# A change to a kernel

A Trainium2 kernel in raw Bass. Each change is traced through the code before it is run; then its result is given, and at the end why.

## The inputs

From the reference program:

~~~python
D_MODEL = 1024
BATCH = 1
SEQ = 1024
DEPTH = 2
DEC_BATCH = 8
DEC_SEQ = 16
PAST_LEN = 256
CHUNK = 64
HGRN_BLOCK = 16
N_AB = (DEPTH + 1) // 2
N_C = DEPTH // 2
H_A = 8
HD_A = 64
W_A = H_A * HD_A
LORA_W = 64
LORA_A = 64
LORA_G = 128
A_COLS = 3 * W_A + LORA_W + LORA_A + LORA_G
A_SPLITS = (W_A, 2 * W_A, 3 * W_A, 3 * W_A + LORA_W, 3 * W_A + LORA_W + LORA_A)
LNX_EPS = 64e-5
H_B = 16
HD_B = 64
W_B = H_B * HD_B
G_B = 2
N_B = 128
CONV_W = 4
XBC = W_B + 2 * G_B * N_B
B_COLS = W_B + XBC + H_B
IN_AB = A_COLS + B_COLS
MIX_AB = W_A + W_B
H_C = 8
DK_C = 128
DV_C = 128
W_C = H_C * DK_C
IN_C = 4 * W_C
D_FF = -(-8 * D_MODEL // (3 * 256)) * 256
kernel_name = 'rwkv7_mamba2_hgrn2_streaming_encoder_step'
~~~

The reference program's inputs, by name, type and shape:

~~~text
x_prompt: float32 [1, 1024, 1024]
x_sample: float32 [8, 16, 1024]
state_rwkv: float32 [8, 1, 8, 64, 64]
state_rwkv_shift: float32 [8, 1, 1792]
state_ssm: float32 [8, 1, 16, 64, 128]
state_conv: float32 [8, 1, 3, 1536]
state_hgrn: float32 [8, 1, 8, 128, 128]
c_prompt: float32 [1, 1024]
c_sample: float32 [8, 1024]
norm_mix_w: float32 [2, 1024]
norm_ffn_w: float32 [2, 1024]
norm_out_w: float32 [1024]
ada_w: float32 [2, 1024, 6144]
ada_b: float32 [2, 6144]
w_in_ab: float32 [1, 1024, 4368]
w_out_ab: float32 [1, 1536, 1024]
mu_a: float32 [1, 1792]
w0: float32 [1, 512]
w2: float32 [1, 64, 512]
a0: float32 [1, 512]
a2: float32 [1, 64, 512]
g2: float32 [1, 128, 512]
k_k: float32 [1, 512]
k_a: float32 [1, 512]
r_k: float32 [1, 8, 64]
lnx_w: float32 [1, 512]
lnx_b: float32 [1, 512]
conv_w: float32 [1, 4, 1536]
conv_b: float32 [1, 1536]
dt_bias: float32 [1, 16]
a_log: float32 [1, 16]
d_skip: float32 [1, 16]
norm_b_w: float32 [1, 1024]
w_in_c: float32 [1, 1024, 4096]
w_out_c: float32 [1, 1024, 1024]
lb_param: float32 [1, 1024]
norm_c_w: float32 [1, 1024]
w_gate: float32 [2, 1024, 2816]
w_up: float32 [2, 1024, 2816]
w_down: float32 [2, 2816, 1024]
~~~

## The kernel

This version passes the check below. Parts that the changes do not touch are left out, as marked.

~~~python
import math
from contextlib import ExitStack, contextmanager
import concourse.bass as bass
from concourse import mybir
F32 = mybir.dt.float32
F32R = mybir.dt.float32r
ACT = mybir.ActivationFunctionType
ALU = mybir.AluOpType
ds = bass.ds
P = 128
D = 1024
KD = D // P
TP = 1024
NS, LS = 8, 16
T = TP + NS * LS
SHIFTS = 10
NT = T // P
NTP = TP // P
CH = 384
# ... lines 20 to 31 left out
A_COLS = 1792
NA = A_COLS // P
JR, JK, JV, JWA, JG = 0, 4, 8, 12, 13
JZ, JX, JB, JC = 14, 22, 30, 32
XBC = 1536
NXBC = XBC // P
HB = 16
IN_AB = 4368
NAB = IN_AB // P
IN_C = 4096
NC_ = IN_C // P
HALO = 3
# ... lines 44 to 52 left out
def bc(ap, axis, n):
    ap = ap.unsqueeze(axis)
    shape = list(ap.shape)
# ... lines 56 to 66 left out
    def sb(self, name, shape, dt=F32):
        return self.ctx.enter_context(self.nc.sbuf_tensor(f"{self.name}_{name}", shape, dt))
# ... lines 69 to 76 left out
def prologue(nc, g, A):
    KS = 2
    PER = KD // KS
    with Phase(nc, "pro") as ph:
# ... lines 81 to 94 left out
        (step, params_in, cond_in, states_in, silu_done, cond_T, params_T, conv_T, first_out, x_T, x_out,
         pm_zero, k_done, rows_out, turned, mod_done, summed, squared) = ph.sems(
            "step params_in cond_in states_in silu_done cond_T params_T conv_T first_out x_T x_out "
# ... lines 98 to 115 left out
        def _(act):
# ... lines 117 to 123 left out
            nc.scalar.activation(sc_rows[:, :], c_rows[:, :], ACT.Silu).then_inc(silu_done, 1)
# ... lines 125 to 170 left out
        def _(dve):
# ... lines 172 to 186 left out
            nc.vector.tensor_copy(g.shiftT[:, :, :], pq[:, 0, 256:256 + NA * NS].rearrange("p (k s) -> p k s", s=NS)
                                  ).then_inc(first_out, 1)
            dve.wait_ge(conv_T, 1)
            nc.vector.tensor_copy(g.convT[:, :, :], pq[:, 1, 0:NXBC * NS * 3].rearrange("p (k s) -> p k s", s=NS * 3))
# ... lines 191 to 203 left out
        def _(pe):
# ... lines 205 to 219 left out
            pe.wait_ge(silu_done, 1)
# ... lines 221 to 233 left out
            for j in range(NA):
                ins = turn(pq[:, 0, 256 + j * NS:256 + (j + 1) * NS], shift_rows[:, j * P:(j + 1) * P], g.ident[0:NS, 0:NS])
            ins.then_inc(params_T, 1)
            for j in range(NXBC):
# ... lines 238 to 274 left out
class Later:
# ... lines 276 to 319 left out
    def take_rows(self, act, slot):
        if slot not in self.ended:
            return
        quad = self.ended[slot]
        act.wait_ge(self.step_done, (quad + 1) * KD)
        if quad:
            act.wait_ge(self.turned, quad)
        self.nc.scalar.copy(self.rows, self.acc).then_inc(self.rows_out, 1)
# ... lines 328 to 337 left out
class Ring:
# ... lines 339 to 347 left out
    def load(self, sp, s, u, kt, src, at, cols=P):
# ... lines 349 to 353 left out
        sp.dma_start(self.raw[:, u, 0:kt, 0:cols], src[:, :, ds(at, cols)]).then_inc(self.raw_in[u], 16)
# ... lines 355 to 365 left out
    def split_step(self, pool, s, u, kt, cols=P, by_half=False, others=False):
        nc = self.nc
        raw, wH, wL = (t[:, u, 0:kt, 0:cols] for t in (self.raw, self.wH, self.wL))
# ... lines 369 to 391 left out
    def multiply(self, pe, s, u, kt, xH, xL, before=None, rows=P, wide=False, by_half=False, ks=None, passed=None):
# ... lines 393 to 399 left out
        def parts(k, low):
            if before:
                before(k, low)
            if by_half and k == kt // 2 and not low:
# ... lines 404 to 407 left out
    def products(self, u, kt, ks, chunks, xH, xL, before=None, rows=P, wide=False, passed=None):
        def product(w, x, k, c):
            n = CH + (SHIFTS if wide and c == NCH - 1 else 0)
# ... lines 411 to 449 left out
def project_gates(nc, g, weights):
    n_pairs = NC_ // 2
    QUERY, FORGET, VALUE, GATE = range(4)
# ... lines 453 to 459 left out
    def kind(j, u):
        return ((FORGET, VALUE) if half <= j < half + HC else (QUERY, GATE))[u]
    with Phase(nc, "in_c") as ph:
# ... lines 463 to 483 left out
        def _(sp):
# ... lines 485 to 489 left out
            def to_pT(row, ap, signal):
                sp.dma_start(g.pT[row * P:(row + 1) * P, HALO:HALO + T], ap).then_inc(signal, 16)
# ... lines 492 to 508 left out
            for j in range(n_pairs):
# ... lines 510 to 515 left out
                if j == half + HC + 1:
# ... lines 517 to 519 left out
                    sp.dma_start(g.late_first[:, :, :],
                                 g.pT[3 * HC * P:5 * HC * P, HALO:HALO + P].rearrange("(j p) c -> p j c", p=P)
# ... lines 522 to 580 left out
        def _(act):
# ... lines 582 to 606 left out
            for j in range(1, n_pairs):
# ... lines 608 to 631 left out
                m.act_group(act, j, lambda act, j: room_free(act, 0, j), meanwhile)
# ... lines 633 to 636 left out
        def _(dve):
# ... lines 638 to 661 left out
            for j in range(1, n_pairs):
                if kind(j - 1, 1) == GATE:
# ... lines 664 to 676 left out
class GatedAdd:
# ... lines 678 to 681 left out
    def vector(self, dve, s, u, first, before, last):
# ... lines 683 to 685 left out
        two = 2 * CH
        for lo, hi, part, m in ((0, two, acc[:, u, 0:2, 0:CH], CH),
                                (two, TP, acc[:, u, 2:3, 0:TP - two], TP - two)):
# ... lines 689 to 695 left out
        nc.vector.tensor_tensor(self.tmp[:, u, :].rearrange("p (s t) -> p s t", t=LS),
                                acc[:, u, 2, TP - two:CH].rearrange("p (s t) -> p s t", t=LS),
# ... lines 698 to 709 left out
def mixer_out(nc, g, weights, parts, gate, name, following, states_out, x_in, room=None):
    parked = g.hidden
    kt = max(parts)
    with Phase(nc, name) as ph:
# ... lines 714 to 721 left out
        for i, n in enumerate(parts):
            table.append((sum(parts[:i]), n, i * half))
# ... lines 724 to 748 left out
        def _(pe):
            for k0, n, first in table:
                def before(k, low):
                    pe.wait_ge(lo_done if low else hi_done, k0 + k + 1)
# ... lines 753 to 799 left out
SLOTS = 4
B11, B21, T1, T2, B22, T3, T4 = range(7)
BX, BY, BZ, BV, BFAR1, BFAR2, BSUM = range(7)
class Mixed:
    def __init__(self, nc, g, ph, layer, which, groups, out1, out2, room, room2, tail=True, rstd=None, ms=None):
# ... lines 805 to 811 stand in the diff
        self.rstd = ph.sb("rstd", [P, T]) if rstd is None else rstd
        by_k = lambda ap: ap[:, 0:KD * NS * LS].rearrange("p (k c) -> p k c", c=NS * LS)
        self.ms = by_k(self.rstd if ms is None else ms)
        self.bias = ph.sb("bias", [P, 2, SHIFTS])
        self.acc = ph.ps("acc", [P, 8, BANK])
# ... lines 817 to 844 left out
    def low(self, pool, slot, src, hi, n, lo):
# ... lines 846 to 863 left out
    def samples_high(self, act):
        copy, at = self.nc.scalar.copy, CH - NS * LS
        act.wait_ge(self.ms_step, 1)
        copy(self.hH[:, :, at:CH], self.ms).then_inc(self.ms_step, 1)
        for a, n in ((CH, SEQS), (CH + SEQS, SHIFTS - SEQS)):
            copy(self.hH[:, :, a:a + n], self.sh[:, :, 0:n]).then_inc(self.ms_step, 1)
    def pool_first(self, pool):
        low, S = self.low, self.S
        pool.wait_ge(self.first_in, self.first)
        low(pool, 2, self.A11, self.a11_hi, 1, self.a11_lo)
        low(pool, 3, self.A12, self.a12_hi, 1, self.a12_lo)
        self.sums(pool, 0)
        low(pool, 0, self.A22, self.a22_hi, 1, self.a22_lo)
        low(pool, 1, self.A21, self.a21_hi, 1, self.a21_lo)
        low(pool, 2, S[:, 0], self.s1_hi, 1, self.s1_lo)
        low(pool, 3, S[:, 1], self.s2_hi, 1, self.s2_lo)
        self.differences(pool, 0)
        low(pool, 2, S[:, 1], self.s4_hi, 1, self.s4_lo)
        low(pool, 1, S[:, 0], self.s3_hi, 1, self.s3_lo)
    def pool_group(self, pool, j, meanwhile=None):
        low, S = self.low, self.S
        pool.wait_ge(self.raw1_in, 16 * j)
        low(pool, 2, self.A11, self.a11_hi, j + 1, self.a11_lo)
        if meanwhile:
            meanwhile()
        low(pool, 3, self.A12, self.a12_hi, j + 1, self.a12_lo)
        self.sums(pool, j)
        low(pool, 0, S[:, 0], self.s1_hi, j + 1, self.s1_lo)
        low(pool, 1, S[:, 1], self.s2_hi, j + 1, self.s2_lo)
        self.differences(pool, j)
        low(pool, 2, S[:, 1], self.s4_hi, j + 1, self.s4_lo)
        low(pool, 3, self.A22, self.a22_hi, j + 1, self.a22_lo)
        low(pool, 0, S[:, 0], self.s3_hi, j + 1, self.s3_lo)
        low(pool, 1, self.A21, self.a21_hi, j + 1, self.a21_lo)
    def product(self, slot, bank, x, start=True, stop=True, n=CH, before=None):
        for k in range(HALF):
            if before:
                before(k)
            for w, lows in ((self.WH, (0, 1)), (self.WL, (0,))):
                for low in lows:
                    ins = self.nc.tensor.matmul(self.acc[:, bank, 0:n], w[:, slot, k, :], x(low, k),
                                                start=start and k == 0 and w is self.WH and low == 0,
                                                stop=stop and k == HALF - 1 and w is self.WL, skip_group_check=True)
        return ins
    def mixed(self, slot, bank, which, **more):
        return self.product(slot, bank, lambda low, k: (self.BH, self.BL)[low][:, which, k, :], **more)
    def far(self, slot, bank, half, first, before=None):
        return self.product(slot, bank, lambda low, k: (self.hH, self.hL)[low][:, half * HALF + k, 0:CH + SHIFTS],
                            start=first, stop=not first, n=CH + SHIFTS, before=before)
# ... lines 913 to 922 left out
    def pe_first(self, pe):
        mixed, far = self.mixed, self.far
# ... lines 925 to 927 left out
        mixed(3, BY, B21, before=lambda k: pe.wait_ge(self.b_lo, HALF + k + 1)).then_inc(self.p2_mm, 1)
        pe.wait_ge(self.samples_ready, 1)
        far(2, BFAR1, 0, True, before=lambda k: pe.wait_ge(self.h_lo, k + 1)).then_inc(self.far1a_mm, 1)
        far(3, BFAR1, 1, False, before=lambda k: pe.wait_ge(self.h_lo, HALF + k + 1)).then_inc(self.far1_mm, 1)
        pe.wait_ge(self.a22_lo, 1)
        far(0, BFAR2, 1, True).then_inc(self.far2b_mm, 1)
        pe.wait_ge(self.a21_lo, 1)
        far(1, BFAR2, 0, False).then_inc(self.far2_mm, 1)
        self.token_sums(pe, 0)
        pe.wait_ge(self.s1_lo, 1)
        mixed(2, BZ, T1, before=lambda k: pe.wait_ge(self.t_lo, k // 2 + 1)).then_inc(self.p5_mm, 1)
# ... lines 939 to 944 left out
        mixed(2, BV, B22, before=lambda k: pe.wait_ge(self.b_lo, 2 * HALF + k + 1)).then_inc(self.p3_mm, 1)
        pe.wait_ge(self.c11_done, 1)
        mixed(0, BY, T4, before=lambda k: pe.wait_ge(self.t_lo, 5 + k // 2)).then_inc(self.p4_mm, 1)
# ... lines 948 to 950 left out
    def pe_group(self, pe, j, between=lambda n: None):
        mixed, far = self.mixed, self.far
        pe.wait_ge(self.a11_lo, j + 1)
        pe.wait_ge(self.far1_out, j)
        far(2, BFAR1, 0, True).then_inc(self.far1a_mm, 1)
# ... lines 956 to 958 left out
        far(3, BFAR1, 1, False).then_inc(self.far1_mm, 1)
# ... lines 960 to 974 left out
        far(3, BFAR2, 1, True).then_inc(self.far2b_mm, 1)
# ... lines 976 to 981 left out
        far(1, BFAR2, 0, False).then_inc(self.far2_mm, 1)
# ... lines 983 to 1004 left out
    def act_first(self, act):
        nc, g, high, S = self.nc, self.g, self.high, self.S
        def far_high(first):
            for k in range(first, first + HALF):
                self.scaled(self.hH[:, k, 0:TP - 2 * CH], g.xT[:, k, 2 * CH:TP], k, self.h_hi)
# ... lines 1010 to 1068 left out
    def act_group(self, act, j, free1, after_s2=None, after_s4=None, at_end=None):
        high, S = self.high, self.S
        act.wait_ge(self.p7_mm, j)
        act.wait_ge(self.s1_set, j + 1)
        high(0, S[:, 0], self.s1_hi)
        act.wait_ge(self.far2_mm, j)
        act.wait_ge(self.s2_set, j + 1)
        high(1, S[:, 1], self.s2_hi)
        if after_s2:
            after_s2()
        free1(act, j)
        self.take_p1(act, j)
        act.wait_ge(self.s4_set, j + 1)
        high(2, S[:, 1], self.s4_hi)
        if after_s4:
            after_s4()
        act.wait_ge(self.far1_mm, j + 1)
        act.wait_ge(self.p2_mm, j + 1)
        high(3, self.A22, self.a22_hi)
        act.wait_ge(self.p5_mm, j + 1)
        act.wait_ge(self.s3_set, j + 1)
        high(0, S[:, 0], self.s3_hi)
        self.take_u2(act, j)
        high(1, self.A21, self.a21_hi)
        if at_end:
            at_end()
# ... lines 1095 to 1112 left out
    def dve_first(self, dve):
# ... lines 1114 to 1120 left out
        tt(self.hL[:, :, at:CH], ms, self.hH[:, :, at:CH].bitcast(F32), ALU.subtract)
        for a, n in ((CH, SEQS), (CH + SEQS, SHIFTS - SEQS)):
            ins = tt(self.hL[:, :, a:a + n], self.sh[:, :, 0:n], self.hH[:, :, a:a + n].bitcast(F32), ALU.subtract)
        ins.then_inc(self.samples_ready, 1)
        for k in range(KD):
            dve.wait_ge(self.h_hi, k + 1)
            self.nc.vector.scalar_tensor_tensor(
                self.hL[:, k, 0:TP - 2 * CH], self.g.xT[:, k, 2 * CH:TP], self.sc[:, k, 0:1],
                self.hH[:, k, 0:TP - 2 * CH].bitcast(F32), ALU.mult, ALU.subtract).then_inc(self.h_lo, 1)
# ... lines 1130 to 1170 left out
    def take_far(self, dve, j, n):
# ... lines 1172 to 1175 left out
        self.nc.vector.tensor_copy(bias, self.acc[:, bank, CH:CH + SHIFTS]).then_inc(out_done, 1)
# ... lines 1177 to 1179 left out
class FirstMixed(Mixed):
# ... lines 1181 to 1190 left out
    def shift_part(self, slot, half, first):
        for k in range(HALF):
            for w, xs in ((self.WH, (self.hH, self.hL)), (self.WL, (self.hH,))):
                for x in xs:
                    ins = self.nc.tensor.matmul(self.acc[:, BFAR1, CH:CH + SHIFTS], w[:, slot, k, :],
                                                x[:, half * HALF + k, CH:CH + SHIFTS],
                                                start=first and k == 0 and w is self.WH and x is self.hH,
                                                stop=not first and k == HALF - 1 and w is self.WL, skip_group_check=True)
        return ins
    def far_tokens(self, pe, slot, half, first):
        return self.product(slot, BFAR1, lambda low, k: (self.hH, self.hL)[low][:, half * HALF + k, 0:CH], start=first,
                            stop=not first, before=lambda k: pe.wait_ge(self.h_lo, half * HALF + k + 1))
    def pe_first(self, pe):
        mixed, far, nc, g = self.mixed, self.far, self.nc, self.g
# ... lines 1205 to 1207 left out
        mixed(3, BY, B21, before=lambda k: pe.wait_ge(self.b_lo, HALF + k + 1)).then_inc(self.p2_mm, 1)
# ... lines 1209 to 1223 left out
        far(0, BFAR2, 1, True).then_inc(self.far2b_mm, 1)
        pe.wait_ge(self.a21_lo, 1)
        far(1, BFAR2, 0, False).then_inc(self.far2_mm, 1)
        self.token_sums(pe, 0)
        pe.wait_ge(self.s1_lo, 1)
        mixed(2, BZ, T1, before=lambda k: pe.wait_ge(self.t_lo, k // 2 + 1)).then_inc(self.p5_mm, 1)
# ... lines 1230 to 1235 left out
        mixed(2, BV, B22, before=lambda k: pe.wait_ge(self.b_lo, 2 * HALF + k + 1)).then_inc(self.p3_mm, 1)
        pe.wait_ge(self.c11_done, 1)
        mixed(0, BY, T4, before=lambda k: pe.wait_ge(self.t_lo, 5 + k // 2)).then_inc(self.p4_mm, 1)
# ... lines 1239 to 1241 left out
    def act_first(self, act):
        nc, g, high, S, at = self.nc, self.g, self.high, self.S, CH - NS * LS
        def far_high(first):
            for k in range(first, first + HALF):
                self.scaled(self.hH[:, k, 0:TP - 2 * CH], g.xT[:, k, 2 * CH:TP], k, self.h_hi)
# ... lines 1247 to 1261 left out
        nc.scalar.copy(self.hH[:, :, at:CH], self.ms).then_inc(self.ms_step, 1)
# ... lines 1263 to 1272 left out
        for a, n in ((CH, SEQS), (CH + SEQS, SHIFTS - SEQS)):
            ins = nc.scalar.copy(self.hH[:, :, a:a + n], self.sh[:, :, 0:n])
# ... lines 1275 to 1303 left out
    def dve_first(self, dve):
# ... lines 1305 to 1313 left out
        tt(self.hL[:, :, at:CH], ms, self.hH[:, :, at:CH].bitcast(F32), ALU.subtract).then_inc(self.ms_lo, 1)
        for k in range(KD):
            dve.wait_ge(self.h_hi, k + 1)
            nc.vector.scalar_tensor_tensor(
                self.hL[:, k, 0:TP - 2 * CH], g.xT[:, k, 2 * CH:TP], self.sc[:, k, 0:1],
                self.hH[:, k, 0:TP - 2 * CH].bitcast(F32), ALU.mult, ALU.subtract).then_inc(self.h_lo, 1)
# ... lines 1320 to 1325 left out
        for a, n in ((CH, SEQS), (CH + SEQS, SHIFTS - SEQS)):
            ins = tt(self.hL[:, :, a:a + n], self.sh[:, :, 0:n], self.hH[:, :, a:a + n].bitcast(F32), ALU.subtract)
# ... lines 1328 to 1341 left out
        self.low_of_difference(dve, T3, 3)
        dve.wait_ge(self.rstd_done, 1)
def project_mixers(nc, g, A):
    N, rest = NAB // 2, IN_AB % P
# ... lines 1346 to 1353 stand in the diff
        later = Later(nc, g, ph, acc[:, BSUM, :], acc[:, BSUM + 1, :], g.ada_rows, 3 * N, 6, g.spare[:, :])
        (parked, stored0, stored1, cleared, spare_free, small_in, masks, copied, biased, mixed_, taken, shifted, tap, conv_done,
         silu_done, rest_in, rest_hi, rest_lo, rest_mm, rest_out, rest_step, rest_taken) = ph.sems(
            "parked stored0 stored1 cleared spare_free small_in masks copied biased mixed tails_taken shifted tap conv_done "
            "silu_done rest_in rest_hi rest_lo rest_mm rest_out rest_step rest_taken")
        stored = (stored0, stored1)
        block = ph.block()
        ada = A["ada_w"].rearrange("l (k p) n -> p l k n", p=P)
# ... lines 1362 to 1373 stand in the diff
            else:
                m.out = m.middle[:, 0:two], g.spare[:, 0:two]
        @block.sync
        def _(sp):
            src = A["w_in_ab"][0].rearrange("(k p) n -> p k n", p=P)
            columns = lambda j, u: src[:, :, tile_at(j, u) * P:(tile_at(j, u) + 1) * P]
# ... lines 1380 to 1388 stand in the diff
            m.load2(sp, 0, columns(0, 1))
            for i, k in enumerate(range(KD // 2, KD, 2)):
                sp.dma_start(m.rooms[i], ada[:, 0, k:k + 2, 0:D]).then_inc(g.shift_in, 16)
            for k in range(KD):
# ... lines 1393 to 1395 left out
            for j in range(1, N):
                if j == 1:
                    sp.wait_ge(spare_free, 1)
                later.load(sp, ada, 3 * j - 1)
                store(2 * j - 2)
                later.load(sp, ada, 3 * j)
# ... lines 1402 to 1404 left out
                else:
                    sp.wait_ge(m.s3_set, N)
                    sp.dma_start(g.raw[:, 0, :, 0:rest], src[:, :, NAB * P:IN_AB]).then_inc(rest_in, 16)
                later.load(sp, ada, 3 * j + 1)
                if j + 1 < N:
                    m.load2(sp, j + 1, columns(j + 1, 1))
            sp.wait_ge(later.step_done, later.n)
            for sem in stored:
                sp.wait_ge(sem, 16 * NA // 2)
            columns_, w2, g2 = first_of_rwkv(g)
            sp.dma_start(columns_, columns_of(g, 0, NA, 0)).then_inc(g.columns_in, 16)
# ... lines 1416 to 1421 left out
            sp.dma_start(g.pT[NAB * P:IN_AB, HALO:HALO + T], rest_cols).then_inc(rest_out, 16)
# ... lines 1423 to 1426 left out
        def _(pool):
# ... lines 1428 to 1473 left out
            for h in range(2):
                pool.wait_ge(rest_hi, h + 1)
                nc.gpsimd.tensor_tensor(m.WL[:, 2 + h, :, 0:rest], g.raw[:, 0, h * HALF:(h + 1) * HALF, 0:rest],
                                        m.WH[:, 2 + h, :, 0:rest].bitcast(F32), ALU.subtract).then_inc(rest_lo, 1)
            pool.wait_ge(small_in, 64)
        @block.tensor
        def _(pe):
            m.pe_first(pe)
# ... lines 1482 to 1488 stand in the diff
                bank, n = REST_BANKS[c], CH + (SHIFTS if c == NCH - 1 else 0)
                pe.wait_ge((m.c12_done, m.far1_out, m.u3_copied)[c], N)
                for h, xs in enumerate(halves):
                    for x in xs:
                        for w, low in ((m.WH, 0), (m.WH, 1), (m.WL, 0)):
                            for k in range(HALF):
                                ins = nc.tensor.matmul(acc[0:rest, bank, 0:n], w[:, 2 + h, k, 0:rest], x(low, h * HALF + k),
                                                       start=h == 0 and k == 0 and x is xs[0] and w is m.WH and low == 0,
                                                       stop=h == 1 and k == HALF - 1 and w is m.WL, skip_group_check=True)
                ins.then_inc(rest_mm, 1)
        @block.scalar
# ... lines 1500 to 1509 stand in the diff
                act.wait_ge((m.far1_added, m.far2_added)[u], j + 1)
                if n in GATE:
                    nc.scalar.activation(out[:, u, 0:TP], out[:, u, 0:TP], ACT.Silu, bias=bias[:, u, 0:1])
                    nc.scalar.activation(out[:, u, TP:T], out[:, u, TP:T], ACT.Silu).then_inc(biased, 1)
                    return
                before = seq(cols[:, u], HALO + TP)[:, :, 0:HALO]
                if n in RWKV:
                    copy(before[:, :, HALO - 1], g.shiftT[:, n, :]).then_inc(copied, 1)
                else:
                    copy(before, g.convT[:, n - JX, :].rearrange("p (s c) -> p s c", c=TAIL)).then_inc(copied, 1)
# ... lines 1520 to 1530 stand in the diff
                nc.scalar.activation(samples(out[:, u]), seq(work[:, u], HALO + TP)[:, :, 0:LS], ACT.Silu,
                                     bias=g.colB[:, at:at + 1]).then_inc(silu_done, 1)
            def take_u3(j):
                sums_at(j)
                place_free(j, 1)
                m.take_u3(act, j)
# ... lines 1537 to 1547 stand in the diff
                    later.take_rows(act, 3 * j + 1)
                if j > 1:
                    m.act_ahead(act, j)
                    add_bias_of(j - 1, 0)
                    take_u3(j - 1)
                    m.act_second(act, j)
                else:
                    take_u3(0)
                    m.act_second(act, 1)
                    add_bias_of(0, 0)
# ... lines 1558 to 1564 stand in the diff
                copy(m.WH[:, 2 + h, :, 0:rest], g.raw[:, 0, h * HALF:(h + 1) * HALF, 0:rest]).then_inc(rest_hi, 1)
            act.wait_ge(m.p3_mm, N)
            rest_high(0)
# ... lines 1568 to 1573 stand in the diff
            tt, stt = nc.vector.tensor_tensor, nc.vector.scalar_tensor_tensor
            rstd = m.rstd
            def far_of(j, u):
                bank, out_done, added = ((BFAR1, m.far1_out, m.far1_added), (BFAR2, m.far2_out, m.far2_added))[u]
# ... lines 1578 to 1590 stand in the diff
                       rstd[:, TP:T].rearrange("p (s t) -> p s t", t=LS), ALU.mult)
                nc.vector.tensor_copy(bias[:, u, :], acc[:, bank, CH:CH + SHIFTS]).then_inc(out_done, 1)
                dve.wait_ge(out_done, j + 1)
                tt(v, v, bc(bias[:, u, 1:SEQS], 2, LS), ALU.add).then_inc(added, 1)
            def first_far(u):
                bank, out_done = ((BFAR1, m.far1_out), (BFAR2, m.far2_out))[u]
                dve.wait_ge((m.far1_mm, m.far2_mm)[u], 1)
                tt(first_far_room(u), acc[:, bank, 0:CH], rstd[:, two:T], ALU.mult)
                nc.vector.tensor_copy(bias[:, u, :], acc[:, bank, CH:CH + SHIFTS]).then_inc(out_done, 1)
            def first_far_room(u):
                return g.spare[:, two + u * CH:two + (u + 1) * CH]
            def place_first(u):
                room, far = m.out[u], first_far_room(u)
                dve.wait_ge((m.far1_out, m.far2_out)[u], 1)
                dve.wait_ge((m.c12_done, m.c21_done)[u], 1)
                nc.vector.tensor_copy(cols[:, u, HALO + two:HALO + TP], far[:, 0:TP - two])
                tt(seq(cols[:, u], HALO + TP)[:, :, HALO:], far[:, TP - two:CH].rearrange("p (s t) -> p s t", t=LS),
                   bc(bias[:, u, 1:SEQS], 2, LS), ALU.add).then_inc((m.far1_added, m.far2_added)[u], 1)
                tt(cols[:, u, HALO:HALO + two], room, rstd[:, 0:two], ALU.mult).then_inc((m.near1, m.near2)[u], 1)
            def sums2(j):
                v = m.out[1]
                dve.wait_ge(m.u3_copied, j + 1)
                tt(v[:, CH:two], v[:, 0:CH], acc[:, BZ, 0:CH], ALU.add).then_inc(m.c22_done, 1)
                dve.wait_ge(m.p4_mm, j + 1)
                tt(v[:, 0:CH], v[:, 0:CH], acc[:, BY, 0:CH], ALU.add).then_inc(m.c21_done, 1)
            def weigh2(j):
                dve.wait_ge(m.c21_done, j + 1)
                tt(m.out[1], m.out[1], rstd[:, 0:two], ALU.mult).then_inc(m.near2, 1)
            def tails(p):
                u = p % 2
                v = cols[:, u, TP:TP + SEQS * (HALO + LS)].rearrange("p (s c) -> p s c", c=HALO + LS)[:, :, 0:TAIL]
                nc.vector.tensor_copy(g.tails[:, sequence[p], :].rearrange("p (s c) -> p s c", c=TAIL), v).then_inc(taken, 1)
            def mix(p):
# ... lines 1624 to 1658 stand in the diff
            later.zero()
            dve.wait_ge(m.t_lo, 6)
            first_far(0)
            m.add_c12(dve, 0)
            first_far(1)
            sums2(0)
            dve.wait_ge(parked, 16 * KD)
            nc.vector.memset(cols, 0.0).then_inc(cleared, 1)
# ... lines 1667 to 1674 left out
            for j in range(1, N):
                finish(2 * j - 1)
                sums_at(j)
                later.take_mod(dve, 3 * j - 1)
                far_of(j, 0)
                m.add_c11(dve, j)
                later.take_mod(dve, 3 * j)
                m.add_c12(dve, j)
                m.weigh1(dve, j)
                finish(2 * j)
                later.take_mod(dve, 3 * j + 1)
                sums2(j)
# ... lines 1687 to 1693 stand in the diff
                         ALU.mult)
            nc.vector.tensor_copy(rest_bias, acc[0:rest, REST_BANKS[2], CH:CH + SHIFTS]).then_inc(rest_step, 1)
            dve.wait_ge(rest_step, 1)
            nc.vector.tensor_scalar(rest_cols[:, 0:TP], rest_cols[:, 0:TP], rest_bias[:, 0:1], None, ALU.add)
            v = samples(rest_cols)
            tt(v, v, bc(rest_bias[:, 1:SEQS], 2, LS), ALU.add).then_inc(rest_taken, 1)
def ffn(nc, g, A, layer, following=None):
    parts = (2, 4, 4, 4, 4, 4)
    N = KF
    first_k = [sum(parts[:p]) for p in range(len(parts))]
    part_with = [p for p, n in enumerate(parts) for _ in range(n)]
    n_down = KD * len(parts)
    with Phase(nc, f"ffn{layer}") as ph:
# ... lines 1707 to 1713 left out
        silu_done, multiplied, hidden_done, stored = ph.sems("silu_done multiplied hidden_done stored")
# ... lines 1715 to 1720 left out
        two = 2 * CH
# ... lines 1722 to 1789 left out
        def _(pe):
# ... lines 1791 to 1793 left out
            for i in range(n_down):
                p, n = part_of(i)
                slot, u, kt = down_slot(i), i % 2, parts[p]
                pair, third = down_banks[u]
# ... lines 1798 to 1808 left out
                for k in range(kt):
                    if n == 0:
                        pe.wait_ge(u_lo, first_k[p] + k + 1)
                    for w, xs in ((m.WH, (uH, uL)), (m.WL, (uH,))):
                        for c in range(NCH):
                            for x in xs:
                                ins = nc.tensor.matmul(acc[:, pair + c if c < 2 else third, 0:CH], w[:, slot, k, :],
# ... lines 1816 to 1819 left out
        def _(act):
            def silu(j):
# ... lines 1822 to 1824 left out
                nc.scalar.activation(gated[:, TP:T], gated[:, TP:T], ACT.Silu).then_inc(silu_done, 1)
# ... lines 1826 to 1840 left out
            for j in range(1, N):
# ... lines 1842 to 1851 left out
                m.act_group(act, j, lambda act, j: act.wait_ge(hidden_done, j))
# ... lines 1853 to 1858 left out
        def _(dve):
            tt, stt = nc.vector.tensor_tensor, nc.vector.scalar_tensor_tensor
            def multiply(j):
                dve.wait_ge(silu_done, j + 1)
# ... lines 1863 to 1873 left out
            def add_tile(i):
                p, n = part_of(i)
                u, last = i % 2, p == len(parts) - 1
                pair, third = down_banks[u]
                dve.wait_ge(down_mm, i + 1)
                xs = g.xT[:, n, 0:two].rearrange("p (c n) -> p c n", n=CH)
                stt(xs, acc[:, pair:pair + 2, 0:CH], gate[:, n, 0:1], xs, ALU.mult, ALU.add)
                stt(g.xT[:, n, two:TP], acc[:, third, 0:TP - two], gate[:, n, 0:1], g.xT[:, n, two:TP], ALU.mult, ALU.add)
# ... lines 1882 to 1885 left out
                tt(by_seq(tmp[:, u, :]), by_seq(acc[:, third, TP - two:CH]), bc(gate[:, n, 1:SEQS], 2, LS), ALU.mult
# ... lines 1887 to 1983 left out
def first_of_rwkv(g):
    n = NA * P
# ... lines 1986 to 2013 left out
def rwkv_tiles(nc, g, A, S, S_samples):
    with Phase(nc, "rwkv") as ph:
# ... lines 2016 to 2026 left out
        columns = first_columns, carve(NA, P)
# ... lines 2028 to 2035 left out
        n_first = NA * P + 2 * WA
# ... lines 2037 to 2088 left out
        def _(sp):
            src = g.pT[0:NA * P, :].rearrange("(j p) c -> p j c", p=P)
# ... lines 2091 to 2093 left out
            for u in range(1, NT):
                if u >= 2:
                    sp.wait_ge(tok_mm, u - 1)
                sp.dma_start(columns[u % 2][:, :, :], src[:, :, HALO + u * P:HALO + (u + 1) * P]).then_inc(loaded[u % 2], 16)
# ... lines 2098 to 2785 left out
def between(nc, g, A, rw_S, rw_S_samples, early, decays, shift_out, conv_out):
    with Phase(nc, "between") as ph:
# ... lines 2788 to 2816 left out
        def _(sp):
            sp.dma_start(dt_raw, g.pT[NAB * P:NAB * P + HB, HALO:HALO + T]).then_inc(dt_in, 16)
# ... lines 2819 to 2871 left out
        def _(pe):
            mm, turn = nc.tensor.matmul, nc.tensor.transpose
            def pieces(first, last):
                for i in range(first, last):
# ... lines 2876 to 2882 left out
                    elif i < N_SHIFT:
                        b = i
                        for j in range(4 * b, min(4 * b + 4, NA)):
                            last_ = g.tails[:, j, :].rearrange("p (s c) -> p s c", c=TAIL)[:, :, TAIL - 1]
                            ins = turn(po[0:SEQS, i % 4, (j % 4) * P:(j % 4 + 1) * P], last_, g.ident[:, :])
                    else:
                        b = i - N_SHIFT
                        for j in range(4 * b, 4 * b + 4):
                            ins = turn(po[0:SEQS * TAIL, i % 4, (j % 4) * P:(j % 4 + 1) * P], g.tails[:, JX + j, :],
# ... lines 2892 to 2920 left out
def first_mixers_of(nc, g, A, rwkv_out, shift_out, conv_out, ssm_out):
    with ExitStack() as outer:
# ... lines 2923 to 2929 left out
        xbc = keep("mb_xbc", [P, 2, NXBC, P])
# ... lines 2931 to 2934 left out
        def early(sp, sequences):
            if sequences[0] == 0:
                sp.dma_start(xbc[:, 0, :, :], columns_of(g, JX, NAB, 0)).then_inc(first_x, 16)
                sp.dma_start(xbc[:, 1, :, :], columns_of(g, JX, NAB, 1)).then_inc(second_x, 16)
                sp.dma_start(zt[:, :, :], columns_of(g, JZ, JX, 0)).then_inc(first_z, 16)
# ... lines 2940 to 2945 left out
def columns_of(g, j0, j1, t):
    at = slice(HALO + t * P, HALO + (t + 1) * P)
    return g.pT[j0 * P:j1 * P, :].rearrange("(j p) c -> p j c", p=P)[:, :, at]
def mamba_tiles(nc, g, A, S, S_samples, decays, shared, xbc, zt, early, firsts, states_in, rwkv_out, ssm_out, following):
    with Phase(nc, "mamba") as ph:
# ... lines 2951 to 2991 left out
        def _(sp):
# ... lines 2993 to 2999 left out
            for u in range(1, NT):
                if u >= 2:
                    sp.wait_ge(skip_done, u - 1)
                    sp.wait_ge(inter_mm, u - 1)
                    sp.dma_start(xbc[:, u % 2, :, :], columns_of(g, JX, NAB, u)).then_inc(x_in[u % 2], 16)
                sp.wait_ge(yz_done, u)
                sp.dma_start(zt[:, :, :], columns_of(g, JZ, JX, u)).then_inc(z_in, 16)
# ... lines 3007 to 3018 left out
        def _(act):
# ... lines 3020 to 3054 left out
            def take_rows(i):
                act.wait_ge(last_T, i + 1)
                if 3 <= i < NS:
                    act.wait_ge(stored[row_of(i)], 16 * (i // 3))
                for half in range(2):
                    nc.scalar.copy(rows_of(i)[:, half * BANK:(half + 1) * BANK], bank[:, (6 if i else 0) + half, :]
                                   ).then_inc(last_out, 1)
            for t in range(-1, NT + 1):
# ... lines 3063 to 3067 left out
                if t == LAST:
                    take_rows(0)
# ... lines 3070 to 3083 left out
            for i in range(1, SEQS):
                take_rows(i)
        @block.gpsimd
        def _(pool):
# ... lines 3088 to 3097 left out
            for e in range(2):
                for gr in range(2):
                    ins = nc.gpsimd.tensor_copy(v(C_e[:, :, e, :])[:, gr, :, e, :],
                                                v(xbc[:, LAST % 2, KB + 2:NXBC, :])[:, gr, :, e, :])
# ... lines 3102 to 3384 left out
def hgrn(nc, g, A, out_p, out_s, following):
    with Phase(nc, "hgrn") as ph:
# ... lines 3387 to 3390 left out
        late, far_room = g.late, ph.sb("far", [P, P])
# ... lines 3392 to 3395 left out
        S = arr("S", 2)
# ... lines 3397 to 3404 left out
        far, mask_e = far_room[:, :], g.row_half
# ... lines 3406 to 3424 left out
        two = lambda ap, i: ap[:, 4 * i:4 * i + 4, :].rearrange("p h c -> p (h c)")
        pair = lambda b: bank[:, b:b + 2, :].rearrange("p a c -> p (a c)")
# ... lines 3427 to 3450 left out
        def _(sp):
            src = g.pT[0:5 * HC * P, :].rearrange("(j p) c -> p j c", p=P)
            for u in range(NT):
                cols = slice(u * P + HALO, u * P + HALO + P)
# ... lines 3455 to 3457 left out
                if u:
                    sp.dma_start(late[:, 0:2 * HC, :], src[:, 3 * HC:5 * HC, cols]).then_inc(late_in, 16)
# ... lines 3460 to 3464 left out
                sp.dma_start(kqg[:, u % 2, 0:2 * HC], src[:, 0:2 * HC, cols]).then_inc(loaded[u % 2], 16)
                if u >= 2:
                    sp.wait_ge(out_done, u - 1)
                sp.dma_start(gate[:, u % 2], src[:, 2 * HC:3 * HC, cols]).then_inc(gate_in[u % 2], 16)
# ... lines 3469 to 3492 left out
        def _(act):
# ... lines 3494 to 3512 left out
            def take_lf(u):
                act.wait_ge(lfT, u + 1)
                copy(flat(lf_tok[:, 0]), pair(0)).then_inc(lf_out, 1)
            def take_v(u):
                act.wait_ge(vT, u + 1)
                copy(flat(v_tok[:, u % 2]), pair(2)).then_inc(v_out, 1)
            def take_k(t):
                act.wait_ge(kT, t + 1)
                copy(flat(k_tok[:, :, :]), pair(6)).then_inc(k_out, 1)
            def take_o(c):
# ... lines 3523 to 3525 left out
                copy(flat(o_[:, :, :]), pair(6)).then_inc(o_done, 1)
# ... lines 3527 to 3529 left out
            def norm(c):
                act.wait_ge(ss_mm, c + 1)
                nc.scalar.activation(flat(rs[:, :, :]), pair(4), ACT.Ln, bias=g.eps[:, 1:2], scale=1.0 / P).then_inc(var1, 1)
# ... lines 3533 to 3542 left out
            for t in range(-1, NT + 1):
# ... lines 3544 to 3560 left out
                if t == LAST:
                    act.wait_ge(inter_mm, HC)
                    act.wait_ge(dec_done, NT)
                    copy(flat(inter), pair(0)).then_inc(inter_out, 1)
# ... lines 3565 to 3571 left out
        def _(pool):
            nc.gpsimd.tensor_copy(sums_r[:, 0:11, :], g.sums).then_inc(sums_set, 1)
            nc.gpsimd.tensor_copy(sums_r[:, 11, :], g.sums[:, 2 + LEVELS.index(8), :]).then_inc(sums_set, 1)
            nc.gpsimd.memset(far, 1.0).then_inc(far_set, 1)
# ... lines 3576 to 3593 left out
        def _(dve):
            tt, stt = nc.vector.tensor_tensor, nc.vector.scalar_tensor_tensor
            nc.vector.memset(S[:, 0, :, :], 0.0).then_inc(S_done, 1)
            def low_part(u):
                dve.wait_ge(lf_out, u + 1)
                tt(flat(lf_tok[:, 1]), pair(0), flat(lf_tok[:, 0]).bitcast(F32), ALU.subtract).then_inc(lf_low, 1)
# ... lines 3600 to 3654 left out
            def far_scores(t):
# ... lines 3656 to 3658 left out
                take(4, far).then_inc(att_far, 1)
# ... lines 3660 to 3924 left out
    def sb(name, shape):
        return ctx.enter_context(nc.sbuf_tensor(name, shape, F32))
# ... lines 3927 to 3946 left out
    def sb(name, shape):
        return ctx.enter_context(nc.sbuf_tensor(name, shape, F32))
# ... lines 3949 to 3955 left out
    g.cols, g.work = place(2, TP + SEQS * (HALO + LS)), place(2, HALO + TP + NS * (HALO + LS))
    g.projected, g.ada_rows = place(2, T), place(GW)
    g.reset = place(4 * P)
    g.ones64, g.before, g.notafter, g.after, g.notafter128, g.after128 = (place(P) for _ in range(6))
# ... lines 3960 to 4026 left out
~~~

## The check

Each version is built for the chip and then run in the instruction-level simulator with its race detector on. The run must end, and the outputs must be finite and agree with the reference within bounds. A version can fail by a data race, a semaphore race, a deadlock, NaN or inf, wrong values, a read of memory that it has not written, or a refusal by the build. The simulator fills memory that was never written with NaN and refuses most reads of bytes that still belong to an earlier tile.

## Change 1, to the kernel above

~~~diff
--- before.py
+++ after.py
@@ -805,7 +805,7 @@
         self.nc, self.g, self.N, self.out, self.tail, self.sq = nc, g, groups, (out1, out2), tail, room2[:, 0:T]
         self.first_in, self.first = g.first_in, 16 * g.firsts
         self.BH, self.BL = (ph.sb(n, [P, 7, HALF, CH], F32R) for n in ("BH", "BL"))
-        self.hH, self.hL = (ph.sb(n, [P, KD, CH + SHIFTS], F32R) for n in ("hH", "hL"))
+        self.hH, self.hL = (ph.sb(n, [P, KD, CH + SHIFTS + 2], F32R) for n in ("hH", "hL"))
         self.WH, self.WL = (ph.sb(n, [P, SLOTS, HALF, P], F32R) for n in ("WH", "WL"))
         self.S = ph.sb("S", [P, 2, HALF, P])
         self.diffs = [r.rearrange("p (k c) -> p k c", c=CH) for r in (room, room2)]
@@ -1346,8 +1346,11 @@
     LONG = HALO + TP + NS * (HALO + LS)
     OUT = LONG - HALO
     RWKV, GATE, XBC_ = range(0, NA), range(JZ, JX), range(JX, NAB)
-    sequence = list(RWKV) + list(XBC_) + list(GATE)
-    two, first_gate = 2 * CH, NA + NXBC
+    plain = NA - (NXBC - len(GATE))
+    sequence = list(RWKV)[:plain] + [n for pair in zip(XBC_, list(RWKV)[plain:] + list(GATE)) for n in pair]
+    two = 2 * CH
+    count_to = lambda tiles, p: sum(n in tiles for n in sequence[:p])
+    not_gate = list(RWKV) + list(XBC_)
     with Phase(nc, "in_ab") as ph:
         m = FirstMixed(nc, g, ph, N)
         acc, bias, cols, work, out = m.acc, m.bias, g.cols, g.work, g.projected
@@ -1362,12 +1365,15 @@
         seq = lambda ap, at: ap[:, at:at + NS * (HALO + LS)].rearrange("p (s c) -> p s c", c=HALO + LS)
         samples = lambda ap: ap[:, TP:T].rearrange("p (s t) -> p s t", t=LS)
         tile_at = lambda j, u: sequence[2 * j + u]
-        gate_pair = lambda j: 2 * j >= first_gate
+        is_gate = lambda j, u: tile_at(j, u) in GATE
+        def taken_before(p):
+            before = [q for q in range(p % 2, p, 2) if sequence[q] in not_gate]
+            return count_to(not_gate, before[-1] + 1) if before else 0
         first_rooms = g.spare[:, 0:T], m.middle
         REST_BANKS = (BV, BFAR1, BX)
-        rest_cols, rest_bias = cols[0:rest, 1, 0:T], work[0:rest, 1, 0:SHIFTS]
+        rest_cols, rest_bias = cols[0:rest, 1, 0:T], cols[0:rest, 1, T:T + SHIFTS]
         def near_of(j, u):
-            return (out[:, u, 0:two] if gate_pair(j) else cols[:, u, HALO:HALO + two])
+            return (out[:, u, 0:two] if is_gate(j, u) else cols[:, u, HALO:HALO + two])
         def sums_at(j):
             if j:
                 m.out = near_of(j, 0), near_of(j, 1)
@@ -1380,9 +1386,9 @@
             def store(p):
                 n, u = sequence[p], p % 2
                 if n in RWKV:
-                    sp.wait_ge(mixed_, p + 1)
+                    sp.wait_ge(mixed_, count_to(RWKV, p + 1))
                 elif n in XBC_:
-                    sp.wait_ge(silu_done, p - NA + 1)
+                    sp.wait_ge(silu_done, count_to(XBC_, p + 1))
                 else:
                     sp.wait_ge(biased, p + 1)
                 sp.dma_start(g.pT[n * P:(n + 1) * P, HALO:HALO + T], out[:, u, :]).then_inc(stored[u], 16)
@@ -1482,7 +1488,7 @@
             for j in range(1, N):
                 m.pe_group(pe, j, lambda n: later.multiply(pe, 3 * j + n))
             pe.wait_ge(rest_lo, 2)
-            far = lambda low, k: (m.hH, m.hL)[low][:, k, :]
+            far = lambda low, k: (m.hH, m.hL)[low][:, k, 0:CH + SHIFTS]
             block_of = lambda which: lambda low, k: (m.BH, m.BL)[low][:, which, k % HALF, :]
             of_chunk = (((block_of(B11),), (block_of(B21),)), ((block_of(B11), block_of(T1)), (block_of(B22),)), ((far,), (far,)))
             for c, halves in enumerate(of_chunk):
@@ -1500,10 +1506,10 @@
         def _(act):
             copy = nc.scalar.copy
             def place_free(j, u):
-                if gate_pair(j):
+                if is_gate(j, u):
                     act.wait_ge(stored[u], 16 * j)
                 elif j:
-                    act.wait_ge(taken, 2 * (j - 1) + u + 1)
+                    act.wait_ge(taken, taken_before(2 * j + u))
             def add_bias_of(j, u):
                 n, p = tile_at(j, u), 2 * j + u
                 act.wait_ge((m.near1, m.near2)[u], j + 1)
@@ -1520,11 +1526,11 @@
                 v = cols[:, u, HALO:HALO + TP]
                 nc.scalar.activation(v, v, ACT.Identity, bias=bias[:, u, 0:1]).then_inc(biased, 1)
             def put(p):
-                if not NA <= p < first_gate:
+                n, u = sequence[p], p % 2
+                if n not in XBC_:
                     return
-                n, u = sequence[p], p % 2
                 i = n - JX
-                act.wait_ge(conv_done, i + 1)
+                act.wait_ge(conv_done, count_to(XBC_, p + 1))
                 act.wait_ge(stored[u], 16 * (p // 2))
                 at = ROW_B["conv_b"] + i
                 nc.scalar.activation(out[:, u, 0:TP], work[:, u, 0:TP], ACT.Silu, bias=g.colB[:, at:at + 1])
@@ -1537,11 +1543,9 @@
             sums_at(0)
             m.act_first(act)
             for j in range(1, N):
-                def after_s2():
+                def after_s4():
                     add_bias_of(j - 1, 1)
                     put(2 * j - 2)
-                    later.take_rows(act, 3 * j - 1)
-                def after_s4():
                     later.take_rows(act, 3 * j)
                 def at_end():
                     put(2 * j - 1)
@@ -1558,7 +1562,7 @@
                 def free1(act, j):
                     sums_at(j)
                     place_free(j, 0)
-                m.act_group(act, j, free1, after_s2, after_s4, at_end)
+                m.act_group(act, j, free1, lambda: later.take_rows(act, 3 * j - 1), after_s4, at_end)
             add_bias_of(N - 1, 0)
             act.wait_ge(rest_in, 16)
             def rest_high(h):
@@ -1568,6 +1572,7 @@
             take_u3(N - 1)
             act.wait_ge(m.p4_mm, N)
             rest_high(1)
+            put(2 * N - 2)
             add_bias_of(N - 1, 1)
         @block.vector
         def _(dve):
@@ -1578,13 +1583,13 @@
                 dve.wait_ge((m.far1_mm, m.far2_mm)[u], j + 1)
                 if j:
                     dve.wait_ge(biased, 2 * (j - 1) + u + 1)
-                if gate_pair(j):
+                if is_gate(j, u):
                     dve.wait_ge(stored[u], 16 * j)
                     tt(out[:, u, two:T], acc[:, bank, 0:CH], rstd[:, two:T], ALU.mult)
                     v = samples(out[:, u])
                 else:
                     if j:
-                        dve.wait_ge(taken, 2 * (j - 1) + u + 1)
+                        dve.wait_ge(taken, taken_before(2 * j + u))
                     v = seq(cols[:, u], HALO + TP)[:, :, HALO:]
                     tt(cols[:, u, HALO + two:HALO + TP], acc[:, bank, 0:TP - two], rstd[:, two:TP], ALU.mult)
                     tt(v, acc[:, bank, TP - two:CH].rearrange("p (s t) -> p s t", t=LS),
@@ -1624,35 +1629,35 @@
                 n, u = sequence[p], p % 2
                 if p >= 2:
                     dve.wait_ge(stored[u], 16 * (p // 2))
-                    dve.wait_ge(mixed_, p - 1)
+                    dve.wait_ge(mixed_, count_to(RWKV, p - 1))
                 tt(work[:, u, HALO:LONG], cols[:, u, HALO - 1:LONG - 1], cols[:, u, HALO:LONG], ALU.subtract
                    ).then_inc(shifted, 1)
-                dve.wait_ge(shifted, p + 1)
+                dve.wait_ge(shifted, count_to(RWKV, p + 1))
                 mu = g.colB[:, ROW_B["mu_a"] + n:ROW_B["mu_a"] + n + 1]
                 stt(out[:, u, 0:TP], work[:, u, HALO:HALO + TP], mu, cols[:, u, HALO:HALO + TP], ALU.mult, ALU.add)
                 stt(samples(out[:, u]), seq(work[:, u], HALO + TP)[:, :, HALO:], mu,
                     seq(cols[:, u], HALO + TP)[:, :, HALO:], ALU.mult, ALU.add).then_inc(mixed_, 1)
             def convolve(p):
-                i, u = sequence[p] - JX, p % 2
-                if i >= 2:
-                    dve.wait_ge(silu_done, i - 1)
+                i, u, nth = sequence[p] - JX, p % 2, count_to(XBC_, p)
+                if sequence[p - 2] in XBC_:
+                    dve.wait_ge(silu_done, count_to(XBC_, p - 1))
                 else:
-                    dve.wait_ge(mixed_, NA)
+                    dve.wait_ge(mixed_, count_to(RWKV, p - 1))
                 for k in range(4):
                     at = ROW_B["conv_w"] + k * NXBC + i
                     w, x = g.colB[:, at:at + 1], cols[:, u, k:k + OUT]
                     if k == 0:
                         nc.vector.tensor_scalar(work[:, u, 0:OUT], x, w, None, ALU.mult).then_inc(tap, 1)
                         continue
-                    dve.wait_ge(tap, 3 * i + k)
+                    dve.wait_ge(tap, 3 * nth + k)
                     stt(work[:, u, 0:OUT], x, w, work[:, u, 0:OUT], ALU.mult, ALU.add).then_inc(
                         tap if k < 3 else conv_done, 1)
             def finish(p):
-                if p >= first_gate:
+                if sequence[p] in GATE:
                     return
-                dve.wait_ge(copied, p + 1)
+                dve.wait_ge(copied, count_to(not_gate, p + 1))
                 dve.wait_ge(biased, p + 1)
-                mix(p) if p < NA else convolve(p)
+                mix(p) if sequence[p] in RWKV else convolve(p)
                 tails(p)
             sums_at(0)
             m.dve_first(dve)
@@ -1687,7 +1692,6 @@
                 weigh2(j)
                 far_of(j, 1)
             later.take_mod(dve, 3 * N - 1)
-            dve.wait_ge(silu_done, NXBC)
             for c in range(NCH):
                 dve.wait_ge(rest_mm, c + 1)
                 tt(rest_cols[:, c * CH:(c + 1) * CH], acc[0:rest, REST_BANKS[c], 0:CH], rstd[0:rest, c * CH:(c + 1) * CH],
~~~

### Trace

1. The hunks, in order.
   - `hH`, `hL`: row length goes from CH+SHIFTS = 394 to 396.
   - `sequence` is reordered; `plain`, `count_to`, `not_gate` are added and `first_gate` is dropped.
   - `gate_pair` becomes `is_gate(j, u)`; `taken_before` is added; `rest_bias` moves from `work` to `cols[..., 1, T:T+SHIFTS]`.
   - `store`: thresholds on `mixed_` and `silu_done`.
   - The rest's `far` is sliced to 0:394.
   - `place_free`, `put`: new thresholds.
   - ACT: `add_bias_of(j-1, 1)` and `put(2j-2)` move from after s2 to after s4; `take_rows(3j-1)` stays after s2.
   - A final `put(2 * N - 2)` is added.
   - `far_of`, `mix`, `convolve`, `finish`: new counts.
   - The DVE wait `silu_done, NXBC` is removed.

2. Sequence. NA=14, NXBC=12, eight gates, so plain = 14-(12-8) = 10. Positions 0..9 are RWKV 0..9. Twelve pairs follow: (22,10), (23,11), (24,12), (25,13), (26,14) ... (33,21). That is 34 tiles, N=17. Even p from 10 on are XBC; odd 11..17 are RWKV 10..13; odd 19..33 are gates. Every tile appears once.

3. The hH row. Growth is 8*2*4 = 64 bytes a tensor, 128 bytes together. Printed uses slice columns: `far` with 0:CH+SHIFTS, `far_tokens` 0:CH, `shift_part` CH:CH+SHIFTS, and the rest's `far` is now sliced. Would columns 394..395, never written, be read? No printed line reads them. Lines that might take a whole row elsewhere are left out.

4. `mixed_` and `shifted`. DVE runs `finish(p)` in rising p, so the RWKV count is the number of RWKV tiles up to p. First: p=2 waits count_to(RWKV, 1) = 1, the mix of p=0. Middle: p=11 waits count_to(RWKV, 10) = 10, which includes p=9, the last user of `work[:, 1]`. Last: p=17 waits count_to(RWKV, 16) = 13, which includes p=15. `store(17)` waits 14, p=17's own increment. `shifted` for p=11 waits 11, correct.

5. `tap`, `conv_done`, `silu_done`. convolve(10): sequence[8] is RWKV, so it waits `mixed_` 9, freeing `work[:, 0]`; nth=0, taps 1..3. convolve(12): sequence[10] is XBC, wait `silu_done` 1; nth=1, taps 4..6. convolve(32): `silu_done` 11, taps 34..36. put(32) waits `conv_done` 12. Only `put` increments `silu_done`, in rising p, so each threshold names its own tile.

6. `copied`, `biased`. Is ACT order still p order after the move? Iteration j issues add_bias(j-1,0), then add_bias(j-1,1) in the group; after the loop (16,0), then (16,1). So `biased` is p+1, gates included. `copied` skips gates: p=20 waits count_to(not_gate, 21) = 20, with only p=19 skipped. Agreement.

7. `taken_before`. p=2: last same-parity tile 0, count 1. p=20: last is 18, count over p=0..18 is 19, as no gate stands below 19. p=22: last is 20, count 20. All correct. Gates (u=1, j≥9) wait `stored[1]` ≥ 16*j instead: at j=9, 144, which is stores p=1..17 landed, so `out[:, 1]` is free after mix(17). `cols[:, 1]` is untouched by gates.

8. Mixed pairs. At j=9 `m.out` becomes a view of cols for u=0 and of out for u=1. The printed users (`sums2`, `weigh2`, `far_of`) take u=1 through `m.out[1]` or `out[:, u]`. `put` writes `out[:, 0]` after `stored[0]` ≥ 16*(p//2). No overlap between the two halves.

9. Does the unchanged SP wait suffice? `sp.wait_ge(sem, 16 * NA // 2)` is 112, seven stores per parity, while RWKV tiles 12 and 13 now lie at p=15, 17, the eighth and ninth stores on `stored[1]`. The following `columns_of(g, 0, NA, 0)` reads them from `g.pT`. By that wait alone this is a DRAM race. However, SP has already passed `store(30)` in iteration 16, which waits `silu_done` 11, that is put(30). ACT issues put(30) in iteration 16, after take_u3(9), whose `place_free(9, 1)` waits `stored[1]` ≥ 144. A full count of 16 per DMA means its data landed, as the Trainium skill's DMA page has it. So the ordering reaches SP through ACT, and the tiles are in memory.

10. Removed `silu_done` wait. It guarded `rest_bias` in `work[:, 1]`. The new place is cols 1152..1161, inside a row of 1024+8*19 = 1176, and clear of `rest_cols` 0:1152. Last users of `cols[:, 1]` are add_bias(8,1) on ACT and mix/tails(17) on DVE. DVE's finish(17) waited `biased` 18, and at p=20 DVE waited `taken` 19, covering tails(17). The `rest_step` wait still separates the copy from its reading as a scalar. Closed.

11. The moved calls: a cycle? DVE's finish(2j-1) at the head of iteration j now waits for ACT after s4. Ahead of that ACT needs `s1_set`, `s2_set`, `s4_set`, `far2_mm` j, take_p1, and `taken` of p=2j-2. The last comes from DVE iteration j-1, and far_of(j-1,0/1) also precede. Pool's `sums` and `differences` stand before anything of DVE iteration j in the printed text. put(2j-2) needs convolve(2j-2), in DVE iteration j-1 after add_bias(j-1,0), already issued on ACT. For j=9 far_of(9,1) needs store(17), which needs mix(17) at that iteration's head. No printed cycle.

12. SP side of the same move: store(2j-2) holds back `later.load(sp, ada, 3 * j)` until after s4. If PE's multiply(3j) stood before the product that take_p1 needs, and waited for weights that this very load sends, a cycle would form. The place of `between` and of p1 in `pe_group` is left out; `far(2, ...)` opens the group without it. ACT also waits for `far1_mm` and `p2_mm` only after `after_s4`. Nothing printed shows the cycle.

13. The end. put(32) is issued after rest_high(1). convolve(32) in DVE iteration 16 needs `biased` 33 from add_bias(16,0), issued earlier. It also needs `stored[0]` ≥ 256, stores p=0..30 even, all on SP by iteration 16. DVE's sums2(16) needs take_u3(16), which precedes put(32). add_bias(16,1) follows and closes with weigh2(16). No hang.

14. Weighing. No fault follows from the printed lines. The riskiest new access is SP's early read of RWKV tiles 12 and 13, closed by `act.wait_ge(stored[u], 16 * j)` behind `store(30)`. Next is the delayed store against PE's left-out order. The forecast is a pass.

Verdict before the run: it passes the check (chance of passing: 77 in 100).

### Result

The version passed the check. It also gave the right result on a Trainium2 chip.

## Why change 1 passed

A near version deadlocked:

~~~text
DeadlockException: Deadlock detected!
simulate(): machine quiescent with 5 timeline(s) still parked — deadlock:
  The program has branches, so an instruction said to be still to come may never run.
  Core 0: SP is stuck at I-657 (DMACopy, kernel.py:1394): in_ab_silu_done (Sem206) is 11 and must be >= 12. Everything found on this core that adds to it has run; ACT I-4829 (Activation, kernel.py:1537) is the last in program order.
[cut]
~~~

From that version to this one:

~~~diff
--- before.py
+++ after.py
@@ -1573,4 +1573,5 @@
             act.wait_ge(m.p4_mm, N)
             rest_high(1)
+            put(2 * N - 2)
             add_bias_of(N - 1, 1)
         @block.vector
~~~

The easiest place to break is the last XBC tile. The new `sequence` puts XBC tiles at even p = 10, 12, ..., 32, so tile 33 stands at p=32, where N=17 and 2N-2=32. In the ACT loop j ends at 16: `put(2 * j - 2)` reaches p=30 and `put(2 * j - 1)` reaches p=31, a gate, where `put` returns. `put(2 * N - 2)` after the loop is therefore the only call for p=32.

Without it the loop makes 11 `silu_done` increments (p=10..30), while `store(32)` waits for `count_to(XBC_, 33)` = 12. The near version's message says exactly this: SP stuck with `in_ab_silu_done` "is 11 and must be >= 12", and every adder found has run. That version differs by this one line.

Its position also holds. ACT's `put(32)` waits for `conv_done` 12 from `convolve(32)`. DVE reaches that through `finish(2 * j)` at j=16, needing `biased` 33 from `add_bias_of(N - 1, 0)`, issued earlier on ACT.

In the kernel before the change the XBC tiles lay at p=14..25, so the loop's own `put` calls covered all twelve. The rule, that increments must reach the awaited count, comes from the code and the message.

The trace in hindsight. The forecast was right. Step 13 decided it: it placed `put(32)` after `rest_high(1)` and showed no hang. It does not say that this call alone supplies the twelfth increment, and step 14 ranks another access as riskiest.

One number is wrong. Step 10 says "inside a row of 1024+8*19 = 1176". The kernel places `cols` as `TP + SEQS * (HALO + LS)`; `bias[:, u, 1:SEQS]` broadcasts over eight samples, which makes SEQS 9 (its definition is left out), so the row is 1024+9*19 = 1195. Columns 1152..1161 fit either way.

Step 13 also misplaces a wait. As written it says `convolve(32)` needs `stored[0]` ≥ 256, but `convolve` has no wait on `stored`; the wait is `act.wait_ge(stored[u], 16 * (p // 2))` in `put(32)`. The sixteen stores it counts are right, so the conclusion stands.

Steps 3, 11 and 12 rested on left-out lines; the run shows no deadlock from the delayed `store` or the moved bias calls.

To carry over. When a tile order changes and a pipelined loop handles the previous index, list which call serves the last tile and count that the increments reach the final wait's threshold, including any call needed after the loop.
